# A change to a kernel

A Trainium2 kernel in Tile. Each change is traced through the code before it is run; then its result is given, and at the end why.

## The inputs

From the reference program:

~~~python
D_MODEL = 1024
BATCH = 1
SEQ = 512
DEPTH = 2
HEAD_DIM = 64
GRID_W = 64
BLOCK = 128
NA_HEADS = 8
NA_ROW_K = 8
NA_COL_K = 16
SW_Q_HEADS = 8
SW_KV_HEADS = 2
SW_WINDOW = 128
DIFF_HEADS = 4
N_BRANCH = 3
BRANCH_W = 512
D_FF = 2816
ROPE_THETA = 10000.0
EPS = 1e-6
NEG = -1e30
A_W = NA_HEADS * HEAD_DIM
B_QW = SW_Q_HEADS * HEAD_DIM
B_KVW = SW_KV_HEADS * HEAD_DIM
C_QKW = 2 * DIFF_HEADS * HEAD_DIM
C_VW = DIFF_HEADS * 2 * HEAD_DIM
SPLIT_SIZES = (A_W, A_W, A_W, B_QW, B_KVW, B_KVW, C_QKW, C_QKW, C_VW, N_BRANCH * D_MODEL)
IN_COLS = sum(SPLIT_SIZES)
kernel_name = "hybrid_natten_swa_diffattn_macaron_encoder"
_drawn_inputs = setup_inputs
def setup_inputs(seed: int = 0) -> dict:
    key = jax.random.key(seed)
    ks = jax.random.split(key, 24)
    L, D, F = DEPTH, D_MODEL, D_FF
    def nrm(k, shape, scale):
        return jax.random.normal(k, shape, jnp.float32) * scale
    def gain(k, n):
        return 1.0 + nrm(k, (L, n), 0.05)
    return {
        "x": nrm(ks[0], (BATCH, SEQ, D), 1.0),
        "ffn1_pre_g": gain(ks[1], D),
        "ffn1_w_gu": nrm(ks[2], (L, D, 2 * F), D ** -0.5),
        "ffn1_w_down": nrm(ks[3], (L, F, D), F ** -0.5),
        "ffn1_post_g": gain(ks[4], D),
        "mix_pre_g": gain(ks[5], D),
        "w_in": nrm(ks[6], (L, D, IN_COLS), D ** -0.5),
        "na_rpb": nrm(ks[7], (L, NA_HEADS, 2 * NA_ROW_K - 1, 2 * NA_COL_K - 1), 0.5),
        "sw_sink": nrm(ks[8], (L, SW_Q_HEADS), 1.0),
        "diff_lambda_q1": nrm(ks[9], (L, HEAD_DIM), 0.1),
        "diff_lambda_k1": nrm(ks[10], (L, HEAD_DIM), 0.1),
        "diff_lambda_q2": nrm(ks[11], (L, HEAD_DIM), 0.1),
        "diff_lambda_k2": nrm(ks[12], (L, HEAD_DIM), 0.1),
        "diff_subln_g": gain(ks[13], 2 * HEAD_DIM),
        "w_branch": nrm(ks[14], (L, N_BRANCH, BRANCH_W, D), BRANCH_W ** -0.5),
        "b_gate": nrm(ks[15], (L, N_BRANCH, D), 0.1),
        "w_out": nrm(ks[16], (L, D, D), D ** -0.5),
        "mix_post_g": gain(ks[17], D),
        "ffn2_pre_g": gain(ks[18], D),
        "ffn2_w_gu": nrm(ks[19], (L, D, 2 * F), D ** -0.5),
        "ffn2_w_down": nrm(ks[20], (L, F, D), F ** -0.5),
        "ffn2_post_g": gain(ks[21], D),
    }
def setup_inputs(seed=0):
    import zlib
    import numpy as np
    out = dict(_drawn_inputs(seed))
    spreads = {}
    factors = {'sw_sink': 8.0, 'diff_lambda_q1': 2.938, 'ffn2_post_g': 2.669}
    for name, (base, spread) in spreads.items():
        noise = np.random.default_rng([zlib.crc32(name.encode()), seed]).standard_normal(out[name].shape)
        drawn = base * np.exp(spread * noise) if base else spread * noise
        out[name] = __import__('jax').numpy.asarray(drawn.astype(out[name].dtype))
    for name, factor in factors.items():
        out[name] = (out[name] * factor).astype(out[name].dtype)
    return out
~~~

## The kernel

This version passes the check below.

~~~python
import math
from contextlib import ExitStack
import numpy as np
import concourse.bass as bass
import concourse.tile as tile
from concourse import mybir
from concourse._compat import with_exitstack
F32 = mybir.dt.float32
F32R = mybir.dt.float32r
AF = mybir.ActivationFunctionType
ALU = mybir.AluOpType
AX = mybir.AxisListType
P = 128
L = 2
D = 1024
KD = D // P
T = 512
NT = T // P
FF = 2816
KF = FF // P
HALVES = (slice(0, T // 2), slice(T // 2, T))
WHOLE = slice(0, T)
EPS = 1e-6
NEG = -1e30
WB = 8
FIRST = 4
TAIL_FF, TAIL_MIX = 1, 2
NBLOCKS = L * (
    2 * (2 * KF * KD + KF * KD + FIRST * KD + TAIL_FF * KF) + (54 + FIRST) * KD + 3 * 4 * KD + KD * KD + TAIL_MIX * KD
)
NTILES = NBLOCKS // WB
QA, KA, VA, QB, KB, VB, QC, KC, VC, GL = 0, 4, 8, 12, 16, 17, 18, 22, 26, 30
COLS = {}
NCOLS = 0
for _l in range(L):
    for _n, _w in (
        ("ffn1_pre_g", 8),
        ("ffn1_post_g", 8),
        ("mix_pre_g", 8),
        ("mix_post_g", 8),
        ("ffn2_pre_g", 8),
        ("ffn2_post_g", 8),
        ("b_gate", 24),
        ("diff_subln_g", 1),
    ):
        COLS[_n, _l] = NCOLS
        NCOLS += _w
ROWN = ("diff_lambda_q1", "diff_lambda_k1", "diff_lambda_q2", "diff_lambda_k2", "sw_sink")
ROWW = 4 * 64 + 8
RPBW = 80
CONSTW = 384 + 128
TABLEW = 512 + 512 + 512 + 384
def window(i):
    return max(0, i - 1), min(NT, i + 2)
def shape_constants():
    t = np.zeros((P, TABLEW), np.float32)
    d = np.arange(P) % 64
    inv = np.float32(10000.0) ** (-np.arange(0, 64, 2, dtype=np.float32) / np.float32(64))
    ang = np.arange(T, dtype=np.float32)[None, :] * inv[d % 32][:, None]
    t[:, 0:512] = np.cos(ang)
    t[:, 512:1024] = np.sin(ang) * np.where(d < 32, -1.0, 1.0)[:, None]
    at = 1024
    ci = np.arange(P) % 16
    for i, deltas in ((0, (0, 1)), (3, (-1, 0)), (1, (-1, 0, 1))):
        q = 16 * i + ci
        start = np.clip(q - 8, 0, 48)
        for dl in deltas:
            k = 16 * (i + dl) + ci
            ok = (k[None, :] >= start[:, None]) & (k[None, :] < start[:, None] + 16)
            t[:, at : at + P] = np.where(ok, 0.0, NEG)
            at += P
    c = np.zeros((P, CONSTW), np.float32)
    at = 0
    q = np.arange(P)[:, None]
    for dl in (-1, 0, 1):
        k = P * dl + np.arange(P)[None, :]
        c[:, at : at + P] = np.where(np.abs(q - k) <= 128, 0.0, NEG)
        at += P
    c[:, at : at + P] = np.eye(P)
    return t, c
@with_exitstack
def encoder_kernel(ctx: ExitStack, tc: tile.TileContext, order, xT, wts, cols, rows, rpb, consts, tables, out):
    nc = tc.nc
    PSUM = bass.MemoryType.PSUM
    cp = ctx.enter_context(tc.tile_pool(name="cp", bufs=1))
    sb = ctx.enter_context(tc.tile_pool(name="sb", bufs=1))
    ps = ctx.enter_context(tc.tile_pool(name="ps", bufs=1, space=PSUM))
    dr = ctx.enter_context(tc.tile_pool(name="dr", bufs=1, space=bass.MemoryType.DRAM))
    phase = [None]
    BUFS = {"h": 8, "x": 24, "t": 6, "r": 2, "wr": 3, "wh": 3, "wl": 3}
    ABUFS = {"f": {"a": 2 * KF}, "m": {"rr": 3, "tx": 6, "st": 16, "g": 10, "s": 8, "pt": 4}}
    PBUFS = {"mm": 3, "at": 4, "o": 1}
    def open_phase(kind):
        pool = ExitStack()
        phase[0] = (kind, pool.enter_context(tc.tile_pool(name=nm("ph"), bufs=1, reuse_waits="tile")))
        return pool
    serial = [0]
    def nm(s):
        serial[0] += 1
        return f"{s}{serial[0]}"
    def big(tag, dt=F32, shape=(P, T), name="v"):
        if tag in BUFS:
            return sb.tile(list(shape), dt, tag=tag, name=nm(name), bufs=BUFS[tag])
        kind, pool = phase[0]
        return pool.tile(list(shape), dt, tag=tag, name=nm(name), bufs=ABUFS[kind][tag])
    def small(tag, w=4, bufs=4):
        return sb.tile([P, w], F32, tag=tag, name=nm(tag), bufs=bufs)
    def bank(tag):
        return ps.tile([P, T], F32, tag=tag, name=nm(tag), bufs=PBUFS[tag])
    V, A, G, PE = nc.vector, nc.scalar, nc.gpsimd, nc.tensor
    def f(t):
        return t.bitcast(F32)
    cons = cp.tile([P, CONSTW], F32, tag="cons", name="cons")
    colt = cp.tile([P, NCOLS], F32, tag="colt", name="colt")
    rowt = cp.tile([P, L, ROWW], F32, tag="rowt", name="rowt")
    ones = cp.tile([P, P], F32, tag="ones", name="ones")
    half = cp.tile([P, NCOLS], F32, tag="half", name="half")
    nlam = cp.tile([P, L], F32, tag="nlam", name="nlam")
    nsink = cp.tile([P, L, 8], F32, tag="nsink", name="nsink")
    gsub = cp.tile([P, L], F32, tag="gsub", name="gsub")
    eps_t = cp.tile([P, 1], F32, tag="eps", name="eps_t")
    maskB = cons[:, 0:384]
    ident = cons[:, 384:512]
    h = [big("h", name="h") for _ in range(KD)]
    nc.scalar.dma_start(colt, cols)
    nc.scalar.dma_start(cons, consts)
    for hs in HALVES:
        for b in range(KD):
            nc.sync.dma_start(h[b][:, hs], xT[b * P : (b + 1) * P, hs])
    G.memset(ones, 1.0)
    G.memset(eps_t, EPS)
    V.tensor_scalar(out=half, in0=colt, scalar1=0.5, scalar2=None, op0=ALU.mult)
    def col(name, l, b=0, t=None):
        c = COLS[name, l] + b
        return (colt if t is None else t)[:, c : c + 1]
    state = {"raw": None, "tile": None}
    HB = WB // 2
    def wblk(name, l, r, c):
        n = len(order)
        if n % WB == 0:
            raw = sb.tile([P, WB, P], F32, tag="wr", name=nm("wr"), bufs=BUFS["wr"])
            nc.sync.dma_start(raw.rearrange("p a b -> p (a b)"), wts[n // WB])
            state["raw"] = raw
        if n % HB == 0:
            raw = state["raw"][:, n % WB : n % WB + HB, :]
            hi, lo = (
                sb.tile([P, HB, P], F32R, tag=t, name=nm(t), bufs=BUFS[t]) for t in ("wh", "wl")
            )
            A.activation(hi, raw, AF.Copy)
            V.tensor_tensor(out=lo, in0=raw, in1=f(hi), op=ALU.subtract)
            state["tile"] = (hi, lo)
        order.append((name, l, r, c))
        hi, lo = state["tile"]
        return hi[:, n % HB, :], lo[:, n % HB, :]
    def mm3(acc, w, x, start, stop):
        PE.matmul(acc, w[0], x[0], start=start, stop=False)
        PE.matmul(acc, w[0], x[1], start=False, stop=False)
        PE.matmul(acc, w[1], x[0], start=False, stop=stop)
    def dense(blocks, X, tags=("mm",), cs=WHOLE, accs=None):
        accs = accs or [bank(tags[i % len(tags)]) for i in range(len(blocks))]
        n = len(X)
        for k in range(n):
            x = X[k][0][:, cs], X[k][1][:, cs]
            for acc, (name, l, r0, c) in zip(accs, blocks):
                mm3(acc[:, cs], wblk(name, l, r0 + k, c), x, k == 0, k == n - 1)
        return accs
    def dense1(name, l, c, X, r0=0, tag="mm"):
        return dense([(name, l, r0, c)], X, (tag,))[0]
    def split(src, tag="a", scale=None, shape=(P, T)):
        hi = big(tag, F32R, shape, name="hi")
        lo = big(tag, F32R, shape, name="lo")
        if scale is None:
            A.activation(hi, src, AF.Copy)
            V.tensor_tensor(out=lo, in0=src, in1=f(hi), op=ALU.subtract)
        else:
            A.activation(hi, src, AF.Copy, scale=scale)
            V.scalar_tensor_tensor(out=lo, in0=src, scalar=scale, in1=f(hi), op0=ALU.mult, op1=ALU.subtract)
        return hi, lo
    def inv_rms(parts, n, nt, extra=None):
        tot = bank("at")
        for t in range(nt):
            c = slice(t * P, (t + 1) * P)
            for i, sq in enumerate(parts):
                PE.matmul(tot[:, t : t + 1], sq[:, c], ones[:, 0:1], start=i == 0, stop=i == len(parts) - 1)
        ms, r = small("ms"), small("rs")
        if extra is None:
            V.tensor_scalar(out=ms[:, :nt], in0=tot[:, :nt], scalar1=1.0 / n, scalar2=EPS, op0=ALU.mult, op1=ALU.add)
        else:
            V.scalar_tensor_tensor(
                out=ms[:, :nt], in0=tot[:, :nt], scalar=1.0 / n, in1=extra, op0=ALU.mult, op1=ALU.add
            )
        A.activation(r[:, :nt], ms[:, :nt], AF.Sqrt)
        V.reciprocal(out=r[:, :nt], in_=r[:, :nt])
        dg = big("t", name="dg")
        for t in range(nt):
            V.tensor_scalar(
                out=dg[:, t * P : (t + 1) * P], in0=ident, scalar1=r[:, t : t + 1], scalar2=None, op0=ALU.mult
            )
        rep = bank("at")
        PE.matmul(rep[:, : nt * P], ones, dg[:, : nt * P], start=True, stop=True)
        return rep[:, : nt * P], ms
    class Squares:
        def __init__(self):
            self.acc, self.last, self.seen = None, [None, None], []
        def add(self, src, cs=WHOLE, last=False):
            if not last and cs not in self.seen and WHOLE not in self.seen:
                if self.acc is None:
                    self.acc = big("t", name="ss")
                self.seen.append(cs)
                A.activation(self.acc[:, cs], src, AF.Square)
                return
            sq = big("t", name="sq")
            A.activation(sq[:, cs], src, AF.Square)
            if last:
                for i, hs in enumerate(HALVES):
                    if cs == WHOLE or cs == hs:
                        self.last[i] = sq
            else:
                G.tensor_tensor(out=self.acc[:, cs], in0=self.acc[:, cs], in1=sq[:, cs], op=ALU.add)
    def begin(update, gcol, first, X):
        s = Squares()
        accs = None
        for i, hs in enumerate(HALVES):
            update(i)
            for b in range(KD):
                hi, lo = X[b]
                A.activation(hi[:, hs], h[b][:, hs], AF.Copy, scale=gcol(b))
                V.scalar_tensor_tensor(
                    out=lo[:, hs], in0=h[b][:, hs], scalar=gcol(b), in1=f(hi)[:, hs], op0=ALU.mult, op1=ALU.subtract
                )
            for b in range(KD):
                s.add(h[b][:, hs], hs, last=b == KD - 1)
            accs = dense(first, X, ("mm", "at"), hs, accs)
        return accs, s
    def finish_rms(s, want_e2):
        sq = big("t", name="sq")
        for hs, q in zip(HALVES, s.last):
            G.tensor_tensor(out=sq[:, hs], in0=s.acc[:, hs], in1=q[:, hs], op=ALU.add)
        rep, ms = inv_rms([sq], D, NT)
        rB = big("r", name="rB")
        V.tensor_copy(rB, rep)
        e2 = None
        if want_e2:
            e2 = small("e2", NT, 2)
            V.tensor_scalar(out=e2, in0=ms, scalar1=EPS, scalar2=None, op0=ALU.mult)
        return rB, e2
    def fresh():
        return [(big("x", F32R, name="hi"), big("x", F32R, name="lo")) for _ in range(KD)]
    def end(name, l, X, group, tail, gcol, e2):
        y = [big("x", name="y") for _ in range(KD)]
        s = Squares()
        def take(b, acc, cs):
            V.tensor_scalar(out=y[b][:, cs], in0=acc[:, cs], scalar1=gcol(b), scalar2=None, op0=ALU.mult)
            s.add(acc[:, cs], cs, last=b == KD - 1)
        for m in range(0, KD - tail, group):
            n = min(group, KD - tail - m)
            for b, acc in enumerate(dense([(name, l, 0, m + i) for i in range(n)], X, ("mm", "at"))):
                take(m + b, acc, WHOLE)
        def scales(i):
            hs = HALVES[i]
            extra = e2[:, 2 * i : 2 * i + 2] if e2 is not None else None
            return inv_rms([s.acc[:, hs], s.last[i][:, hs]], D, 2, extra)[0]
        def part(i):
            for m in range(KD - tail, KD):
                acc = dense([(name, l, 0, m)], X, ("mm",) if m % 2 else ("at",), HALVES[i])[0]
                take(m, acc, HALVES[i])
        part(0)
        reps = [scales(0)]
        part(1)
        def update(i):
            hs = HALVES[i]
            if i == 1:
                reps.append(scales(1))
            for b in range(KD):
                V.tensor_tensor(out=y[b][:, hs], in0=y[b][:, hs], in1=reps[i], op=ALU.mult)
                G.tensor_tensor(out=h[b][:, hs], in0=h[b][:, hs], in1=y[b][:, hs], op=ALU.add)
        return update
    def ffn(l, which, update):
        gu, dn = f"ffn{which}_w_gu", f"ffn{which}_w_down"
        X = fresh()
        firsts = [(gu, l, 0, 0), (gu, l, 0, 1), (gu, l, 0, KF), (gu, l, 0, KF + 1)]
        (g0, g1, u0, u1), s = begin(update, lambda b: col(f"ffn{which}_pre_g", l, b), firsts, X)
        rB, e2 = finish_rms(s, True)
        act = []
        def finish(pg, pu):
            t = big("t", name="t")
            V.tensor_tensor(out=t, in0=pg, in1=rB, op=ALU.mult)
            A.activation(t, t, AF.Silu)
            V.tensor_tensor(out=t, in0=t, in1=pu, op=ALU.mult)
            act.append(split(t, "a"))
        finish(g0, u0)
        finish(g1, u1)
        for m in range(2, KF):
            finish(dense1(gu, l, m, X), dense1(gu, l, KF + m, X, tag="at"))
        return end(dn, l, act, 2, TAIL_FF, lambda b: col(f"ffn{which}_post_g", l, b, half), e2)
    def perm(ap):
        return ap.rearrange("p (r j c) -> p j r c", r=8, j=4)
    def natural(ap):
        return ap.rearrange("p (j r c) -> p j r c", r=8, j=4)
    def stacks(x, both):
        hi, lo = split(x, "tx")
        res = []
        for s in range(2):
            own = slice(64 * s, 64 * s + 64)
            st = big("st", F32R, name="st")
            nc.sync.dma_start(f(st)[0:64], f(hi)[own])
            nc.sync.dma_start(f(st)[64:128], f(lo)[own])
            sw = None
            if both:
                sw = big("st", F32R, name="sw")
                nc.sync.dma_start(f(sw)[0:64], f(lo)[own])
                nc.sync.dma_start(f(sw)[64:128], f(hi)[own])
            res.append((st, sw))
        return res
    def turn(x, heads):
        tp = bank("at")
        for b in range(NT):
            PE.transpose(tp[:, b * P : (b + 1) * P], x[:, b * P : (b + 1) * P], ident)
        if heads == 2:
            v = [big("st", F32R, (P, 2, 2, P), name="v") for _ in range(2)]
            for g in range(2):
                src = tp[:, g * 256 : g * 256 + 256].rearrange("p (b h d) -> p b h d", b=2, h=2)
                vv = v[g].rearrange("p b h (e d) -> p b h e d", e=2)
                A.activation(vv[:, :, :, 0, :], src, AF.Copy)
                V.tensor_tensor(out=vv[:, :, :, 1, :], in0=src, in1=f(v[g]).rearrange("p b h (e d) -> p b h e d", e=2)[:, :, :, 0, :], op=ALU.subtract)
            return lambda j, s: v[j // 2][:, j % 2, s, :]
        return split(tp, "st")
    def softmax_pv(sq, sk, vof, bias, scale, sink, odst, oview):
        ss, nmx = [], small("nmx")
        for i in range(NT):
            j0, j1 = window(i)
            n = (j1 - j0) * P
            sp = bank("at")[:, :n]
            qs = sq[0][:, i * P : (i + 1) * P]
            PE.matmul(sp, qs, sk[0][:, j0 * P : j1 * P], start=True, stop=False)
            PE.matmul(sp, qs, sk[1][:, j0 * P : j1 * P], start=False, stop=True)
            s = big("s", shape=(P, 3 * P), name="s")[:, :n]
            V.tensor_tensor_reduce(
                out=s, in0=sp, in1=bias(i), scale=-1.0, scalar=3e38, op0=ALU.add, op1=ALU.min,
                accum_out=nmx[:, i : i + 1],
            )
            ss.append(s)
        if sink is not None:
            V.tensor_scalar(out=nmx, in0=nmx, scalar1=scale, scalar2=sink[1], op0=ALU.mult, op1=ALU.min)
        l = small("l")
        for i in range(NT):
            A.activation(ss[i], ss[i], AF.Exp, scale=-scale, bias=nmx[:, i : i + 1], accum_out=l[:, i : i + 1])
        if sink is not None:
            es = small("es")
            A.activation(es, nmx, AF.Exp, bias=sink[0])
            V.tensor_tensor(out=l, in0=l, in1=es, op=ALU.add)
        V.reciprocal(out=l, in_=l)
        for i in range(NT):
            V.tensor_scalar(out=ss[i], in0=ss[i], scalar1=l[:, i : i + 1], scalar2=None, op0=ALU.mult)
        op = bank("o")
        for j in range(NT):
            i0, i1 = window(j)
            n = (i1 - i0) * P
            tp = bank("at")[:, :n]
            for i in range(i0, i1):
                c = (j - window(i)[0]) * P
                PE.transpose(tp[:, (i - i0) * P : (i - i0 + 1) * P], ss[i][:, c : c + P], ident)
            hi, lo = split(tp, "pt", shape=(P, n))
            o = op[:, i0 * P : i1 * P]
            PE.matmul(o, vof(j), hi, start=j == 0, stop=False, skip_group_check=True)
            PE.matmul(o, vof(j), lo, start=False, stop=j == NT - 1, skip_group_check=True)
        t = big("t", shape=(64, T), name="ot")
        A.activation(t, op[64:128, :], AF.Copy)
        V.tensor_tensor(out=odst, in0=oview(op[0:64, :]), in1=oview(t), op=ALU.add)
    def rope(acc, cosR, sinR):
        raw = big("tx", name="raw")
        A.activation(raw, acc, AF.Copy)
        sh = big("tx", name="sh")
        for q in range(4):
            o = q ^ 1
            nc.sync.dma_start(sh[32 * q : 32 * q + 32], raw[32 * o : 32 * o + 32])
        x = big("tx", name="x")
        V.tensor_tensor(out=x, in0=acc, in1=cosR, op=ALU.mult)
        G.tensor_tensor(out=sh, in0=sh, in1=sinR, op=ALU.mult)
        V.tensor_tensor(out=x, in0=x, in1=sh, op=ALU.add)
        return x
    def mixer(l, update):
        w = "w_in"
        X = fresh()
        firsts = [(w, l, 0, QA), (w, l, 0, QA + 1), (w, l, 0, KA), (w, l, 0, KA + 1)]
        (q0, q1, k0, k1), s = begin(update, lambda b: col("mix_pre_g", l, b), firsts, X)
        rB, _ = finish_rms(s, False)
        kept = [dr.tile([P, T], F32, tag="kept", name=nm("kept"), bufs=KD) for _ in range(KD)]
        for b in range(KD):
            nc.sync.dma_start(kept[b], h[b])
        rB8 = big("rr", name="rB8")
        cosR = big("rr", name="cosR")
        sinR = big("rr", name="sinR")
        G.tensor_scalar(out=rB8, in0=rB, scalar1=0.125, scalar2=None, op0=ALU.mult)
        masks = {}
        for dst, c0, tag in ((cosR, 0, "tx"), (sinR, 512, "tx")):
            tab = big(tag, name="tab")
            nc.sync.dma_start(tab, tables[:, c0 : c0 + T])
            G.tensor_tensor(out=dst, in0=tab, in1=rB, op=ALU.mult)
        for c0, n in ((0, 512), (512, 384)):
            m = big("g", name="mask")
            nc.sync.dma_start(m[:, :n], tables[:, 1024 + c0 : 1024 + c0 + n])
            for b in range(0, n, P):
                masks[(c0 + b) // P] = m[:, b:]
        def biases(hd):
            raw = big("g", shape=(P, 8, 48), name="braw")
            for r in range(8):
                src = bass.AP(rpb.tensor, ((l * 8 + hd) * 15 + 7 - r) * RPBW, [[1, 16], [RPBW, 8], [1, 48]])
                nc.sync.dma_start(raw[16 * r : 16 * r + 16], src)
            edge = big("g", name="bedge")
            mid = big("g", shape=(P, 3 * P), name="bmid")
            def put(dst, m0, d0, nd):
                src = raw[:, :, 0:48]
                (ps0, pn), _, _ = src.ap
                V.tensor_tensor(
                    out=dst.rearrange("p (d r c) -> p d r c", r=8, c=16),
                    in0=bass.AP(src.tensor, src.offset + 47 - 16 * d0, [[ps0, pn], [-16, nd], [48, 8], [-1, 16]]),
                    in1=masks[m0][:, : nd * P].rearrange("p (d r c) -> p d r c", r=8, c=16),
                    op=ALU.add,
                )
            put(edge[:, 0:256], 0, 1, 2)
            put(edge[:, 256:512], 2, 0, 2)
            put(mid, 4, 0, 3)
            return lambda i: edge[:, 0:256] if i == 0 else edge[:, 256:512] if i == NT - 1 else mid
        def scaled(acc, r, p):
            x = big("tx", name="x")
            if p:
                V.tensor_tensor(out=natural(x), in0=perm(acc), in1=perm(r), op=ALU.mult)
            else:
                V.tensor_tensor(out=x, in0=acc, in1=r, op=ALU.mult)
            return x
        OT = {}
        def qkv_a(q, k, v):
            sq, sk = stacks(scaled(q, rB8, True), False), stacks(scaled(k, rB, True), True)
            return sq, sk, turn(scaled(v, rB, True), 2)
        def attn_a(p, sq, sk, vof):
            o = big("t", name="o")
            for s in range(2):
                softmax_pv(
                    sq[s], sk[s], lambda j, s=s: vof(j, s), biases(2 * p + s), 1.0, None,
                    perm(o[64 * s : 64 * s + 64, :]), natural,
                )
            OT["a", p] = split(o, "h")
        def bias_b(i):
            return maskB[:, P:] if i == 0 else maskB[:, : 2 * P] if i == NT - 1 else maskB
        def attn_b(p, sq, skb, vofb):
            o = big("t", name="o")
            for s in range(2):
                hd = 2 * p + s
                kv = hd // 4
                softmax_pv(
                    sq[s], skb[kv], lambda j, kv=kv: vofb(j, kv), bias_b, 0.125,
                    (rowt[:, l, 256 + hd : 257 + hd], nsink[:, l, hd : hd + 1]),
                    o[64 * s : 64 * s + 64, :], lambda ap: ap,
                )
            OT["b", p] = split(o, "x")
        oc, totc = [], []
        def attn_c(sq, sk, v):
            vh, vl = v
            aa = []
            for i in range(NT):
                pm = []
                lc = small("lc", 2)
                nm2 = small("nm2", 2)
                for s in range(2):
                    sp = bank("at")
                    qs = sq[s][0][:, i * P : (i + 1) * P]
                    PE.matmul(sp, qs, sk[s][0], start=True, stop=False)
                    PE.matmul(sp, qs, sk[s][1], start=False, stop=True)
                    V.tensor_reduce(out=nm2[:, s : s + 1], in_=sp, axis=AX.X, op=ALU.max)
                    V.tensor_scalar(
                        out=nm2[:, s : s + 1], in0=nm2[:, s : s + 1], scalar1=-0.125, scalar2=None, op0=ALU.mult
                    )
                    e = big("s", name="e")
                    A.activation(
                        e, sp, AF.Exp, scale=0.125, bias=nm2[:, s : s + 1], accum_out=lc[:, s : s + 1]
                    )
                    pm.append(e)
                V.reciprocal(out=lc, in_=lc)
                V.tensor_scalar(
                    out=pm[1], in0=pm[1], scalar1=lc[:, 1:2], scalar2=nlam[:, l : l + 1], op0=ALU.mult, op1=ALU.mult
                )
                V.scalar_tensor_tensor(
                    out=pm[0], in0=pm[0], scalar=lc[:, 0:1], in1=pm[1], op0=ALU.mult, op1=ALU.add
                )
                aa.append(pm[0])
            op = bank("o")
            for j in range(NT):
                tp = bank("at")
                for i in range(NT):
                    PE.transpose(tp[:, i * P : (i + 1) * P], aa[i][:, j * P : (j + 1) * P], ident)
                hi, lo = split(tp, "pt")
                js = slice(j * P, (j + 1) * P)
                PE.matmul(op, vh[:, js], hi, start=j == 0, stop=False)
                PE.matmul(op, vh[:, js], lo, start=False, stop=False)
                PE.matmul(op, vl[:, js], hi, start=False, stop=j == NT - 1)
            o = big("h", name="oc")
            V.tensor_copy(o, op)
            oc.append(o)
            sqt = big("t", name="sqt")
            A.activation(sqt, op, AF.Square)
            tot = bank("at")
            for t in range(NT):
                PE.matmul(tot[:, t : t + 1], sqt[:, t * P : (t + 1) * P], ones[:, 0:1], start=True, stop=True)
            ms = small("msc")
            V.tensor_scalar(out=ms, in0=tot[:, :NT], scalar1=1.0 / P, scalar2=EPS, op0=ALU.mult, op1=ALU.add)
            totc.append(ms)
        gate, merged = {}, [None] * KD
        def gates(n, *ms):
            for m in ms:
                pg = dense1(w, l, GL + n * KD + m, X)
                t = big("g", name="gate")
                V.tensor_tensor(out=t, in0=pg, in1=rB, op=ALU.mult)
                A.activation(t, t, AF.Tanh, scale=0.5, bias=col("b_gate", l, n * KD + m, half))
                gate[n, m] = t
        def combine(n, key, *ms):
            for m in ms:
                py = dense1("w_branch", l, m, [OT[key, k] for k in range(4)], r0=n * 4)
                t = gate.pop((n, m))
                V.scalar_tensor_tensor(out=t, in0=t, scalar=1.0, in1=py, op0=ALU.add, op1=ALU.mult)
                if n == 0:
                    merged[m] = t
                else:
                    G.tensor_tensor(out=merged[m], in0=merged[m], in1=t, op=ALU.add)
        def unit(n, key, *ms):
            for m in ms:
                gates(n, m)
                combine(n, key, m)
        def qkv_b(c):
            return stacks(rope(dense1(w, l, c, X), cosR, sinR), c == KB)
        def qkv_c(hd):
            sq = stacks(rope(dense1(w, l, QC + hd, X), cosR, sinR), False)
            sk = stacks(rope(dense1(w, l, KC + hd, X), cosR, sinR), True)
            return sq, sk, turn(scaled(dense1(w, l, VC + hd, X), rB, False), 1)
        a0 = qkv_a(q0, k0, dense1(w, l, VA, X))
        a1 = qkv_a(q1, k1, dense1(w, l, VA + 1, X))
        attn_a(0, *a0)
        a2 = qkv_a(*[dense1(w, l, c + 2, X) for c in (QA, KA, VA)])
        attn_a(1, *a1)
        a3 = qkv_a(*[dense1(w, l, c + 3, X) for c in (QA, KA, VA)])
        attn_a(2, *a2)
        skb = qkv_b(KB)
        vofb = turn(scaled(dense1(w, l, VB, X), rB, False), 2)
        b0 = qkv_b(QB)
        attn_a(3, *a3)
        b1 = qkv_b(QB + 1)
        attn_b(0, b0, skb, vofb)
        unit(0, "a", 0, 1)
        b2 = qkv_b(QB + 2)
        unit(0, "a", 2, 3)
        attn_b(1, b1, skb, vofb)
        unit(0, "a", 4, 5)
        b3 = qkv_b(QB + 3)
        unit(0, "a", 6, 7)
        attn_b(2, b2, skb, vofb)
        c0 = qkv_c(0)
        attn_b(3, b3, skb, vofb)
        c1 = qkv_c(1)
        attn_c(*c0)
        unit(1, "b", 0, 1, 2)
        c2 = qkv_c(2)
        attn_c(*c1)
        unit(1, "b", 3, 4, 5)
        c3 = qkv_c(3)
        attn_c(*c2)
        unit(1, "b", 6, 7)
        attn_c(*c3)
        gates(2, 0, 1, 2)
        for hd in range(4):
            A.activation(totc[hd], totc[hd], AF.Sqrt)
            V.reciprocal(out=totc[hd], in_=totc[hd])
            dg = big("t", name="dg")
            for t in range(NT):
                V.tensor_scalar(
                    out=dg[:, t * P : (t + 1) * P], in0=ident, scalar1=totc[hd][:, t : t + 1], scalar2=None, op0=ALU.mult
                )
            rep = bank("at")
            PE.matmul(rep, ones, dg, start=True, stop=True)
            V.scalar_tensor_tensor(
                out=oc[hd], in0=oc[hd], scalar=gsub[:, l : l + 1], in1=rep, op0=ALU.mult, op1=ALU.mult
            )
            OT["c", hd] = split(oc[hd], "x")
        combine(2, "c", 0, 1, 2)
        unit(2, "c", *range(3, KD))
        for b in range(KD):
            h[b] = big("h", name="h")
            nc.sync.dma_start(h[b], kept[b])
        M = [split(merged[m], "st", 0.5) for m in range(KD)]
        return end("w_out", l, M, 3, TAIL_MIX, lambda b: col("mix_post_g", l, b), None)
    def prepare():
        nc.sync.dma_start(rowt.rearrange("p a b -> p (a b)"), rows.partition_broadcast(P))
        for l in range(L):
            lam_init = 0.8 - 0.6 * math.exp(-0.3 * l)
            e = small("lam", 2, 2)
            for i in range(2):
                pr = small("lampr", 64, 2)
                V.tensor_tensor(out=pr, in0=rowt[:, l, 128 * i : 128 * i + 64], in1=rowt[:, l, 128 * i + 64 : 128 * i + 128], op=ALU.mult)
                V.tensor_reduce(out=e[:, i : i + 1], in_=pr, axis=AX.X, op=ALU.add)
            A.activation(e, e, AF.Exp)
            V.tensor_tensor(out=nlam[:, l : l + 1], in0=e[:, 1:2], in1=e[:, 0:1], op=ALU.subtract)
            V.tensor_scalar(out=nlam[:, l : l + 1], in0=nlam[:, l : l + 1], scalar1=-lam_init, scalar2=None, op0=ALU.add)
            V.tensor_scalar(out=nsink[:, l, :], in0=rowt[:, l, 256:264], scalar1=-1.0, scalar2=None, op0=ALU.mult)
            V.tensor_scalar(
                out=gsub[:, l : l + 1], in0=col("diff_subln_g", l), scalar1=1.0 - lam_init, scalar2=None, op0=ALU.mult
            )
    def update(i):
        pass
    for l in range(L):
        with open_phase("f"):
            update = ffn(l, 1, update)
        if l == 0:
            prepare()
        with open_phase("m"):
            update = mixer(l, update)
        with open_phase("f"):
            update = ffn(l, 2, update)
    for i, hs in enumerate(HALVES):
        update(i)
        for b in range(KD):
            nc.sync.dma_start(out[b * P : (b + 1) * P, hs], h[b][:, hs])
    assert len(order) == NBLOCKS, (len(order), NBLOCKS)
def build(order):
    import concourse.bacc as bacc
    nc = bacc.Bacc("TRN2", target_bir_lowering=False, num_devices=1)
    shapes = {
        "xT": (D, T),
        "wts": (NTILES, P, WB * P),
        "cols": (P, NCOLS),
        "rows": (L * ROWW,),
        "rpb": (L * 8 * 15 * RPBW,),
        "consts": (P, CONSTW),
        "tables": (P, TABLEW),
    }
    args = [nc.dram_tensor(f"in_{n}_dram", s, F32, kind="ExternalInput").ap() for n, s in shapes.items()]
    args.append(nc.dram_tensor("out_0_dram", (D, T), F32, kind="ExternalOutput").ap())
    with tile.TileContext(nc) as tc:
        encoder_kernel(tc, order, *args)
    return nc
def layout(order, inputs):
    a = {n: np.asarray(v) for n, v in inputs.items()}
    wts = np.empty((NTILES, P, WB, P), np.float32)
    for i, (name, l, r, c) in enumerate(order):
        m = a[name][l]
        m = m.reshape(-1, m.shape[-1])
        wts[i // WB, :, i % WB, :] = m[r * P : (r + 1) * P, c * P : (c + 1) * P]
    cols = np.empty((P, NCOLS), np.float32)
    for (n, l), c in COLS.items():
        v = a[n][l].reshape(-1, P)
        cols[:, c : c + len(v)] = v.T
    rows = np.concatenate([a[n][l].reshape(-1) for l in range(L) for n in ROWN])
    rpb = np.zeros((L, 8, 15, RPBW), np.float32)
    rpb[..., 16 : 16 + 31] = a["na_rpb"][..., ::-1]
    tables, consts = shape_constants()
    return {
        "in_xT_dram": np.ascontiguousarray(a["x"].reshape(T, D).T),
        "in_wts_dram": wts.reshape(NTILES, P, WB * P),
        "in_cols_dram": cols,
        "in_rows_dram": np.ascontiguousarray(rows),
        "in_rpb_dram": rpb.reshape(-1),
        "in_consts_dram": consts,
        "in_tables_dram": tables,
    }
def kernel(**inputs):
    from concourse.bass_utils import run_bass_kernel_spmd
    order = []
    nc = build(order)
    r = run_bass_kernel_spmd(nc, [layout(order, inputs)], core_ids=[0])
    return np.ascontiguousarray(r.results[0]["out_0_dram"].T).reshape(1, T, D)
~~~

## The check

Each version is built for the chip and then run in the instruction-level simulator with its race detector on. The run must end, and the outputs must be finite and agree with the reference within bounds. A version can fail by a data race, a semaphore race, a deadlock, NaN or inf, wrong values, a read of memory that it has not written, or a refusal by the build. The simulator fills memory that was never written with NaN and refuses most reads of bytes that still belong to an earlier tile. Tile gives a tile its slot at its first write; tiles of one tag take their slots in the order in which the code first writes them, while other ready work may be reordered; a deadlock over slots is found when the kernel is built.

## Change 1, to the kernel above

~~~diff
--- before.py
+++ after.py
@@ -23,10 +23,10 @@
 EPS = 1e-6
 NEG = -1e30
 WB = 8
-FIRST = 4
 TAIL_FF, TAIL_MIX = 1, 2
+PAD_FF = -(TAIL_FF * KF) % 4
 NBLOCKS = L * (
-    2 * (2 * KF * KD + KF * KD + FIRST * KD + TAIL_FF * KF) + (54 + FIRST) * KD + 3 * 4 * KD + KD * KD + TAIL_MIX * KD
+    2 * (2 * KF * KD + KF * KD + TAIL_FF * KF + PAD_FF) + 54 * KD + 3 * 4 * KD + KD * KD + TAIL_MIX * KD
 )
 NTILES = NBLOCKS // WB
 QA, KA, VA, QB, KB, VB, QC, KC, VC, GL = 0, 4, 8, 12, 16, 17, 18, 22, 26, 30
@@ -87,8 +87,8 @@
     ps = ctx.enter_context(tc.tile_pool(name="ps", bufs=1, space=PSUM))
     dr = ctx.enter_context(tc.tile_pool(name="dr", bufs=1, space=bass.MemoryType.DRAM))
     phase = [None]
-    BUFS = {"h": 8, "x": 24, "t": 6, "r": 2, "wr": 3, "wh": 3, "wl": 3}
-    ABUFS = {"f": {"a": 2 * KF}, "m": {"rr": 3, "tx": 6, "st": 16, "g": 10, "s": 8, "pt": 4}}
+    BUFS = {"h": 8, "x": 24, "t": 6, "r": 2, "wr": 3, "wh": 4, "wl": 4}
+    ABUFS = {"f": {"a": 2 * KF}, "m": {"rr": 3, "tx": 5, "st": 16, "g": 10, "s": 2, "pt": 4}}
     PBUFS = {"mm": 3, "at": 4, "o": 1}
     def open_phase(kind):
         pool = ExitStack()
@@ -156,14 +156,17 @@
         PE.matmul(acc, w[0], x[0], start=start, stop=False)
         PE.matmul(acc, w[0], x[1], start=False, stop=False)
         PE.matmul(acc, w[1], x[0], start=False, stop=stop)
-    def dense(blocks, X, tags=("mm",), cs=WHOLE, accs=None):
+    def dense(blocks, X, tags=("mm",), cs=WHOLE, accs=None, ws=None):
         accs = accs or [bank(tags[i % len(tags)]) for i in range(len(blocks))]
         n = len(X)
+        kept = []
         for k in range(n):
             x = X[k][0][:, cs], X[k][1][:, cs]
-            for acc, (name, l, r0, c) in zip(accs, blocks):
-                mm3(acc[:, cs], wblk(name, l, r0 + k, c), x, k == 0, k == n - 1)
-        return accs
+            for i, (acc, (name, l, r0, c)) in enumerate(zip(accs, blocks)):
+                w = ws[k * len(blocks) + i] if ws else wblk(name, l, r0 + k, c)
+                kept.append(w)
+                mm3(acc[:, cs], w, x, k == 0, k == n - 1)
+        return (accs, kept) if cs == HALVES[0] else accs
     def dense1(name, l, c, X, r0=0, tag="mm"):
         return dense([(name, l, r0, c)], X, (tag,))[0]
     def split(src, tag="a", scale=None, shape=(P, T)):
@@ -200,7 +203,8 @@
         PE.matmul(rep[:, : nt * P], ones, dg[:, : nt * P], start=True, stop=True)
         return rep[:, : nt * P], ms
     class Squares:
-        def __init__(self):
+        def __init__(self, eng):
+            self.eng = eng
             self.acc, self.last, self.seen = None, [None, None], []
         def add(self, src, cs=WHOLE, last=False):
             if not last and cs not in self.seen and WHOLE not in self.seen:
@@ -216,39 +220,40 @@
                     if cs == WHOLE or cs == hs:
                         self.last[i] = sq
             else:
-                G.tensor_tensor(out=self.acc[:, cs], in0=self.acc[:, cs], in1=sq[:, cs], op=ALU.add)
+                self.eng.tensor_tensor(out=self.acc[:, cs], in0=self.acc[:, cs], in1=sq[:, cs], op=ALU.add)
     def begin(update, gcol, first, X):
-        s = Squares()
-        accs = None
+        s = Squares(V)
+        accs = ws = None
         for i, hs in enumerate(HALVES):
-            update(i)
             for b in range(KD):
+                update(i, b)
                 hi, lo = X[b]
                 A.activation(hi[:, hs], h[b][:, hs], AF.Copy, scale=gcol(b))
                 V.scalar_tensor_tensor(
                     out=lo[:, hs], in0=h[b][:, hs], scalar=gcol(b), in1=f(hi)[:, hs], op0=ALU.mult, op1=ALU.subtract
                 )
+            if i == 0:
+                update(1, None)
+                accs, ws = dense(first, X, ("mm", "at"), hs)
+            else:
+                dense(first, X, (), hs, accs, ws)
             for b in range(KD):
                 s.add(h[b][:, hs], hs, last=b == KD - 1)
-            accs = dense(first, X, ("mm", "at"), hs, accs)
         return accs, s
     def finish_rms(s, want_e2):
-        sq = big("t", name="sq")
-        for hs, q in zip(HALVES, s.last):
-            G.tensor_tensor(out=sq[:, hs], in0=s.acc[:, hs], in1=q[:, hs], op=ALU.add)
-        rep, ms = inv_rms([sq], D, NT)
         rB = big("r", name="rB")
-        V.tensor_copy(rB, rep)
-        e2 = None
-        if want_e2:
-            e2 = small("e2", NT, 2)
-            V.tensor_scalar(out=e2, in0=ms, scalar1=EPS, scalar2=None, op0=ALU.mult)
+        e2 = small("e2", NT, 2) if want_e2 else None
+        for i, hs in enumerate(HALVES):
+            rep, ms = inv_rms([s.acc[:, hs], s.last[i][:, hs]], D, 2)
+            V.tensor_copy(rB[:, hs], rep)
+            if want_e2:
+                V.tensor_scalar(out=e2[:, 2 * i : 2 * i + 2], in0=ms[:, :2], scalar1=EPS, scalar2=None, op0=ALU.mult)
         return rB, e2
     def fresh():
         return [(big("x", F32R, name="hi"), big("x", F32R, name="lo")) for _ in range(KD)]
     def end(name, l, X, group, tail, gcol, e2):
         y = [big("x", name="y") for _ in range(KD)]
-        s = Squares()
+        s = Squares(G)
         def take(b, acc, cs):
             V.tensor_scalar(out=y[b][:, cs], in0=acc[:, cs], scalar1=gcol(b), scalar2=None, op0=ALU.mult)
             s.add(acc[:, cs], cs, last=b == KD - 1)
@@ -262,24 +267,28 @@
             return inv_rms([s.acc[:, hs], s.last[i][:, hs]], D, 2, extra)[0]
         def part(i):
             for m in range(KD - tail, KD):
-                acc = dense([(name, l, 0, m)], X, ("mm",) if m % 2 else ("at",), HALVES[i])[0]
+                acc = dense([(name, l, 0, m)], X, ("mm",) if m % 2 else ("at",), HALVES[i])
+                acc = acc[0][0] if i == 0 else acc[0]
                 take(m, acc, HALVES[i])
         part(0)
         reps = [scales(0)]
         part(1)
-        def update(i):
+        def update(i, b):
             hs = HALVES[i]
-            if i == 1:
+            if b is None:
                 reps.append(scales(1))
-            for b in range(KD):
-                V.tensor_tensor(out=y[b][:, hs], in0=y[b][:, hs], in1=reps[i], op=ALU.mult)
-                G.tensor_tensor(out=h[b][:, hs], in0=h[b][:, hs], in1=y[b][:, hs], op=ALU.add)
+                return
+            V.tensor_tensor(out=y[b][:, hs], in0=y[b][:, hs], in1=reps[i], op=ALU.mult)
+            G.tensor_tensor(out=h[b][:, hs], in0=h[b][:, hs], in1=y[b][:, hs], op=ALU.add)
         return update
+    def align():
+        while len(order) % HB:
+            order.append(order[-1])
     def ffn(l, which, update):
         gu, dn = f"ffn{which}_w_gu", f"ffn{which}_w_down"
         X = fresh()
-        firsts = [(gu, l, 0, 0), (gu, l, 0, 1), (gu, l, 0, KF), (gu, l, 0, KF + 1)]
-        (g0, g1, u0, u1), s = begin(update, lambda b: col(f"ffn{which}_pre_g", l, b), firsts, X)
+        firsts = [(gu, l, 0, 0), (gu, l, 0, KF)]
+        (g0, u0), s = begin(update, lambda b: col(f"ffn{which}_pre_g", l, b), firsts, X)
         rB, e2 = finish_rms(s, True)
         act = []
         def finish(pg, pu):
@@ -289,10 +298,11 @@
             V.tensor_tensor(out=t, in0=t, in1=pu, op=ALU.mult)
             act.append(split(t, "a"))
         finish(g0, u0)
-        finish(g1, u1)
-        for m in range(2, KF):
+        for m in range(1, KF):
             finish(dense1(gu, l, m, X), dense1(gu, l, KF + m, X, tag="at"))
-        return end(dn, l, act, 2, TAIL_FF, lambda b: col(f"ffn{which}_post_g", l, b, half), e2)
+        update = end(dn, l, act, 2, TAIL_FF, lambda b: col(f"ffn{which}_post_g", l, b, half), e2)
+        align()
+        return update
     def perm(ap):
         return ap.rearrange("p (r j c) -> p j r c", r=8, j=4)
     def natural(ap):
@@ -327,6 +337,7 @@
         return split(tp, "st")
     def softmax_pv(sq, sk, vof, bias, scale, sink, odst, oview):
         ss, nmx = [], small("nmx")
+        sall, at = big("s", shape=(P, NT * T), name="s"), 0
         for i in range(NT):
             j0, j1 = window(i)
             n = (j1 - j0) * P
@@ -334,7 +345,8 @@
             qs = sq[0][:, i * P : (i + 1) * P]
             PE.matmul(sp, qs, sk[0][:, j0 * P : j1 * P], start=True, stop=False)
             PE.matmul(sp, qs, sk[1][:, j0 * P : j1 * P], start=False, stop=True)
-            s = big("s", shape=(P, 3 * P), name="s")[:, :n]
+            s = sall[:, at : at + n]
+            at += n
             V.tensor_tensor_reduce(
                 out=s, in0=sp, in1=bias(i), scale=-1.0, scalar=3e38, op0=ALU.add, op1=ALU.min,
                 accum_out=nmx[:, i : i + 1],
@@ -382,8 +394,8 @@
     def mixer(l, update):
         w = "w_in"
         X = fresh()
-        firsts = [(w, l, 0, QA), (w, l, 0, QA + 1), (w, l, 0, KA), (w, l, 0, KA + 1)]
-        (q0, q1, k0, k1), s = begin(update, lambda b: col("mix_pre_g", l, b), firsts, X)
+        firsts = [(w, l, 0, QA), (w, l, 0, KA)]
+        (q0, k0), s = begin(update, lambda b: col("mix_pre_g", l, b), firsts, X)
         rB, _ = finish_rms(s, False)
         kept = [dr.tile([P, T], F32, tag="kept", name=nm("kept"), bufs=KD) for _ in range(KD)]
         for b in range(KD):
@@ -458,6 +470,7 @@
         def attn_c(sq, sk, v):
             vh, vl = v
             aa = []
+            sall = big("s", shape=(P, NT * T), name="s")
             for i in range(NT):
                 pm = []
                 lc = small("lc", 2)
@@ -471,7 +484,7 @@
                     V.tensor_scalar(
                         out=nm2[:, s : s + 1], in0=nm2[:, s : s + 1], scalar1=-0.125, scalar2=None, op0=ALU.mult
                     )
-                    e = big("s", name="e")
+                    e = big("tx", name="e") if s else sall[:, i * T : (i + 1) * T]
                     A.activation(
                         e, sp, AF.Exp, scale=0.125, bias=nm2[:, s : s + 1], accum_out=lc[:, s : s + 1]
                     )
@@ -533,7 +546,7 @@
             sk = stacks(rope(dense1(w, l, KC + hd, X), cosR, sinR), True)
             return sq, sk, turn(scaled(dense1(w, l, VC + hd, X), rB, False), 1)
         a0 = qkv_a(q0, k0, dense1(w, l, VA, X))
-        a1 = qkv_a(q1, k1, dense1(w, l, VA + 1, X))
+        a1 = qkv_a(*[dense1(w, l, c + 1, X) for c in (QA, KA, VA)])
         attn_a(0, *a0)
         a2 = qkv_a(*[dense1(w, l, c + 2, X) for c in (QA, KA, VA)])
         attn_a(1, *a1)
@@ -603,7 +616,7 @@
             V.tensor_scalar(
                 out=gsub[:, l : l + 1], in0=col("diff_subln_g", l), scalar1=1.0 - lam_init, scalar2=None, op0=ALU.mult
             )
-    def update(i):
+    def update(i, b):
         pass
     for l in range(L):
         with open_phase("f"):
@@ -614,9 +627,10 @@
             update = mixer(l, update)
         with open_phase("f"):
             update = ffn(l, 2, update)
+    update(1, None)
     for i, hs in enumerate(HALVES):
-        update(i)
         for b in range(KD):
+            update(i, b)
             nc.sync.dma_start(out[b * P : (b + 1) * P, hs], h[b][:, hs])
     assert len(order) == NBLOCKS, (len(order), NBLOCKS)
 def build(order):
~~~

### Trace

1. The diff in order.
 - Constants: `FIRST` goes, `PAD_FF` comes, `NBLOCKS` changes.
 - Tags: `wh`/`wl` 3→4, `tx` 6→5, `s` 8→2 (tiles now 2048 wide).
 - `dense`: optional `ws`, and a tuple return for `HALVES[0]`.
 - `Squares`: takes an engine. `begin`: per-block `update(i, b)`, `scales(1)` earlier, weights reused in half 1, squares after the matmuls.
 - `finish_rms`: by halves. `end`: unpacks the tuple, per-block update. `align`: pads `order`.
 - ffn and mixer: two first blocks instead of four.
 - `softmax_pv`/`attn_c`: one `sall` each; the second branch's `e` moves to `tx`.
 - Tail: `update(1, None)` before the output loop.

2. Does the block count agree with `NBLOCKS`? An ffn draws first blocks 2*8=16, the other 21 pairs 21*16=336, `end` 7*22=154, and `part` twice 22: 550. `-(TAIL_FF * KF) % 4` is (-22)%4=2, and `align` takes 550 to 552. The mixer draws 54*8=432, 96, 48 for six output blocks and 2*16=32: 608. Total 2*(1104+608)=3424, equal to the formula; 428 tiles. Every section starts on a multiple of 8.

3. Can padding skip a load? `if n % WB == 0` is tested in `wblk`; `align` moves only 550→552 within a group of four, so block 552 itself goes through `wblk`, loads `raw` and makes a new hi/lo. `layout` fills the pads from `order[-1]`, never read by a matmul. The assertion holds.

4. Do 16 kept blocks fit in `wh`/`wl`? `HB`=4, the start is a multiple of 4, so blocks 0–3, 4–7, 8–11, 12–15 take four tiles of each tag: exactly 4 slots. In half 1 `ws[k * len(blocks) + i]` gives 0,1 for k=0, 8,9 for k=4, 14,15 for k=7, the order of `kept.append(w)`. No `wblk` call comes between the halves, so no fifth tile is wanted before the last read. An unaligned start would need five; step 2 excludes it.

5. Return types. `cs == HALVES[0]` is true in half 0 of `begin` (unpacked as `accs, ws`) and in `part(0)` (`acc[0][0]`). `WHOLE` and half 1 return the list; `dense1` stays correct. With `tags=()`, `accs or [...]` short-circuits, so no modulo by zero.

6. PSUM in `begin`. Half 1's first matmul has `start=True` in a bank whose half 0 is complete. The Trainium skill's PSUM page says that such a start clears bits over the bank and not data, so half 0's sums survive; half 1 then sets its own columns. Banks of `at`: `reps[0]`, `tot`, `reps[1]`, one accumulator, at most four even if all stay live. `finish_rms` then takes `tot` and `rep` beside the accumulator and `reps[1]`. With `mm` 3 and `o` 1 the eight banks stay.

7. Are the values of `update` ready? `reps=[scales(0)]`; `update(0, b)` reads `reps[0]`; `update(1, None)` appends `scales(1)`, which reads `s.acc`, `s.last[1]` from `part(1)`; only then does i=1 call `update(1, b)`. At the end of the program the append precedes both halves. The initial stub accepts `(i, b)`. `h[b]` in half 0 is updated before its `A.activation`, and the later `s.add` reads the same updated half.

8. `finish_rms`. `s.acc[:, hs]` sums b=0..6, `s.last[i]` holds b=7. Parts are 256 wide, `inv_rms` with nt=2 reads columns 0–255 of them and returns a 256-wide `rep`; `rB[:, hs]` matches. `ms[:, :2]` is written and goes to `e2` columns 0–1, then 2–3. Both halves are written before `rB` or `e2` is read. Live `t` tiles: acc, two lasts, one temporary, `dg`: five of six. Moving adds to VectorE gives two SBUF inputs, both from partition 0, so the skill's hang condition on differing quadrants does not arise.

9. Does `s` with two wide tiles hold? `softmax_pv` widths are 256+384+384+256=1280 of 2048; Exp, scaling and transposes stay within each `ss[i]`, written first by the reduce. `attn_c` writes `sall[:, i*512:(i+1)*512]` for i=0..3, up to 2048; `aa[i][:, j*P:...]` stays inside. Each call needs one slot, and the earlier call's tile ends at its transposes. No unwritten column is read.

10. Can `tx` with five deadlock? `rope` takes raw, sh, x; `split` then takes hi, lo: five, with raw and sh already finished by program order. `attn_c` takes one `e` per trip, done at `scalar_tensor_tensor`. Most of the st tiles that c1's `tx` tiles feed wait on `attn_b(3)`, earlier in the code and free of `tx`; c2's wait on `attn_c(*c0)`, also earlier. At c0 the st count is skb[1] 2 + vofb 2 + b3 2 + c0 8 = 14, and at c1 it is c0 8 + c1 8 = 16. In the cases traced here each holder's last use is earlier in the code than the write that waits for its slot, so these waits point backwards; no cycle among them.

11. `qkv_a` for pair 1: three `dense1` on `mm` need three banks; q0 and a0's V bank were consumed by `scaled` before. k0 in `at` was too. The remaining pairs use the same pattern with three banks.

12. SBUF space, in KiB: h 16, x 48, t 12, r 4, wr 12, wh 8, wl 8 = 108. Mixer phase: rr 6, tx 10, st 32, g 20, s 16, pt 8 = 92. Sum 200 KiB = 204800 B. The constants, rounded to 32 B: 2048+608+2112+512+608+32+64+32+32=6048. Small tags: ms, rs, nmx, l, es, lc, nm2, msc 8*128=1024, e2 64, lam 64, lampr 512: 1664. Total 212512 against about 208 KiB (about 212,800): about 300 B spare. The ffn phase, 88 KiB, is 4 KiB lower. The skill calls 208 KiB approximate, so this margin is thin but positive; one more `tx` tile would not have fitted.

13. Forecast. No fault was met. The riskiest new access is the half-1 read of the kept weight slices, closed by `align` and the four slots. The residual doubt is the about 300 B of spare SBUF. A pass is expected.

Verdict before the run: it passes the check (chance of passing: 87 in 100).

### Result

The version passed the check.

## Why change 1 passed

A near version deadlocked:

~~~text
DeadlockException: Deadlock detected!
Tile wh577_3059 (needed by I-3061, InstActivation from kernel.py::148) is waiting for a slot of tag 'wh' of pool 'sb' (bufs=4); all of that tag's slots are held by wh536_2894, wh570_3009, wh572_3025, wh575_3043.
Tile wr649_3375 (needed by I-3376, InstDMACopy from kernel.py::141) is waiting for a slot of tag 'wr' of pool 'sb' (bufs=3); all of that tag's slots are held by wr574_3041, wr621_3262, wr643_3340.
[cut]
~~~

From that version to this one:

~~~diff
--- before.py
+++ after.py
@@ -25,6 +25,7 @@
 WB = 8
 TAIL_FF, TAIL_MIX = 1, 2
+PAD_FF = -(TAIL_FF * KF) % 4
 NBLOCKS = L * (
-    2 * (2 * KF * KD + KF * KD + TAIL_FF * KF) + 54 * KD + 3 * 4 * KD + KD * KD + TAIL_MIX * KD
+    2 * (2 * KF * KD + KF * KD + TAIL_FF * KF + PAD_FF) + 54 * KD + 3 * 4 * KD + KD * KD + TAIL_MIX * KD
 )
 NTILES = NBLOCKS // WB
@@ -281,4 +282,7 @@
             G.tensor_tensor(out=h[b][:, hs], in0=h[b][:, hs], in1=y[b][:, hs], op=ALU.add)
         return update
+    def align():
+        while len(order) % HB:
+            order.append(order[-1])
     def ffn(l, which, update):
         gu, dn = f"ffn{which}_w_gu", f"ffn{which}_w_down"
@@ -297,5 +301,7 @@
         for m in range(1, KF):
             finish(dense1(gu, l, m, X), dense1(gu, l, KF + m, X, tag="at"))
-        return end(dn, l, act, 2, TAIL_FF, lambda b: col(f"ffn{which}_post_g", l, b, half), e2)
+        update = end(dn, l, act, 2, TAIL_FF, lambda b: col(f"ffn{which}_post_g", l, b, half), e2)
+        align()
+        return update
     def perm(ap):
         return ap.rearrange("p (r j c) -> p j r c", r=8, j=4)
~~~

The riskiest change is keeping weights across both halves. `begin` keeps 16 blocks from half 0 and reads them again through `ws` in half 1, so each `wh` and `wl` tile among them stays held until then. With `HB` = 4, 16 blocks that start on a multiple of four fill exactly four tiles, and `BUFS` gives four slots of each tag.

An ffn draws 550 blocks, and 550 % 4 = 2. `while len(order) % HB:` in `align` appends two entries, so the next section starts at 552, and `PAD_FF` counts them. The mixer draws 608, a multiple of four. Every `begin` therefore starts aligned.

The near version lacks these lines. The mixer's first blocks, 550 to 565, then straddle five tiles: two blocks in the last ffn tile, four in each of three more, two in a fifth. The message shows it: `wh577_3059` waits while `wh536_2894`, `wh570_3009`, `wh572_3025` and `wh575_3043` hold all four slots. The first is freed only after half 1 has read it, which comes after the half 0 matmuls that need the fifth. The `wr` line is likely a consequence: `wr574_3041` is the raw tile that still has to feed `wh577_3059`.

The slot rule comes from the message. The original kernel drew blocks afresh in each half, so it kept none.

The trace in hindsight. The forecast was right. Step 4 decided it, with step 2 behind it: 16 aligned blocks take four tiles, and "An unaligned start would need five" is what the near version's message shows. The recount agrees: 550 blocks padded to 552, a mixer of 608, 3424 in all, 428 tiles; st at 16; SBUF 212512 B with about 300 B spare. The pass settles the doubt about SBUF space for this builder and the slot orders of `tx`, `s` and `st`. No step rested on left-out lines. The run on a chip is not run.

To carry over. When weight slices are kept for a second pass, count the pool tiles that they straddle from the actual starting index, not from the block count alone; where the blocks would fill whole tiles, a start that is off the tile boundary adds one tile, and a tag sized exactly then deadlocks if the first tile is freed only by second-pass reads that must come after the first-pass matmuls that need the added tile.
